# A change to a kernel

A Trainium2 kernel in Tile for eight cores. Each change is traced through the code before it is run; then its result is given, and at the end why.

## The inputs

From the reference program:

~~~python
D_MODEL = 1024
BATCH = 1
SEQ = 1024
DEPTH = 1
HEAD_DIM = 64
A_HEADS = 8
A_WIDTH = A_HEADS * HEAD_DIM
B_HEADS = 8
B_WIDTH = B_HEADS * HEAD_DIM
B_KV = 2
B_HPG = B_HEADS // B_KV
KV_W = B_KV * HEAD_DIM
N_GATES = B_HEADS * 3
CHUNK = 128
L_CMP = 32
STRIDE_CMP = 16
CMP_HIDDEN = 256
L_SEL = 64
N_SEL = 16
WIN = 512
Q_BLOCK = 128
ROPE_THETA = 10000.0
N_GROUPS = 4
EXPERTS_PER_GROUP = 4
N_EXPERTS = N_GROUPS * EXPERTS_PER_GROUP
TOP_K_IN_GROUP = 2
D_FF_EXPERT = 512
D_PLE = 256
EPS = 1e-6
NEG = -1e30
FORCE = 1e6
OFF_Q = 2 * A_WIDTH
OFF_KV = OFF_Q + B_WIDTH
OFF_GATE = OFF_KV + 6 * KV_W
D_IN = OFF_GATE + N_GATES
kernel_name = 'hymba_gmlp_nsa_hiermoe_ple'
~~~

The reference program's inputs, by name, type and shape, before any split over the cores:

~~~text
x: bfloat16 [1, 1024, 1024]
p: bfloat16 [1, 1, 1024, 256]
norm_mix: bfloat16 [1, 1024]
w_in: bfloat16 [1, 1024, 2328]
gmlp_v_norm: bfloat16 [1, 512]
gmlp_w_s: bfloat16 [1, 8, 128, 128]
gmlp_b_s: bfloat16 [1, 8, 128]
cmp_pe_k: bfloat16 [1, 32, 64]
cmp_w1_k: bfloat16 [1, 2048, 256]
cmp_w2_k: bfloat16 [1, 256, 64]
cmp_pe_v: bfloat16 [1, 32, 64]
cmp_w1_v: bfloat16 [1, 2048, 256]
cmp_w2_v: bfloat16 [1, 256, 64]
out_norm_a: bfloat16 [1, 512]
out_norm_b: bfloat16 [1, 512]
w_o: bfloat16 [1, 1024, 1024]
norm_moe: bfloat16 [1, 1024]
router_group: bfloat16 [1, 1024, 4]
router_expert: bfloat16 [1, 1024, 16]
moe_w_gate: bfloat16 [1, 16, 1024, 512]
moe_w_up: bfloat16 [1, 16, 1024, 512]
moe_w_down: bfloat16 [1, 16, 512, 1024]
norm_ple: bfloat16 [1, 1024]
w_ple_proj: bfloat16 [1, 256, 1024]
w_ple_gate: bfloat16 [1, 1024, 1024]
norm_final: bfloat16 [1024]
~~~

## The kernel

This version passes the check below. Parts that the changes do not touch are left out, as marked.

~~~python
import contextlib
import numpy as np
import ml_dtypes
import concourse.bass as bass
from concourse import mybir
F32 = mybir.dt.float32
F16 = mybir.dt.float16
BF = mybir.dt.bfloat16
I32 = mybir.dt.int32
U32 = mybir.dt.uint32
ACT = mybir.ActivationFunctionType
ALU = mybir.AluOpType
AX = mybir.AxisListType
GROUPS = [list(range(8))]
EPS = 1e-6
# ... lines 16 to 26 left out
def _consts():
    P = 128
    ident = np.eye(P, dtype=np.float32)
# ... lines 30 to 35 left out
    f16 = {"ident": ident, "identP": np.concatenate([ident[:, 0::2], ident[:, 1::2]], 1),
           "iota": np.broadcast_to(np.arange(P), (P, P))}
    bf = {}
    bf["tril"] = (k <= q).astype(np.float32)
# ... lines 40 to 45 left out
    f32 = {"ident": ident}
# ... lines 47 to 58 left out
def kernel(tc, ins, outs):
    nc = tc.nc
    ccs, (c16, o16), (cbf, obf), (c32, o32) = _consts()
    pid = nc.sync.partition_id()
    dcs = nc.inline_tensor(ccs, name="constcs")
    d16 = nc.inline_tensor(c16, name="const16")
    dbf = nc.inline_tensor(cbf, name="constbf")
# ... lines 66 to 71 left out
    did = nc.inline_tensor(c32, name="const32")
    es = contextlib.ExitStack()
    with es:
        sb = es.enter_context(tc.sbuf_pool(name="sb", bufs=1))
        wk = es.enter_context(tc.sbuf_pool(name="wk", bufs=2))
        ps = es.enter_context(tc.psum_pool(name="ps", bufs=1))
        dr = es.enter_context(tc.tile_pool(name="dr", bufs=1, space=bass.MemoryType.DRAM))
        def psA(dt=F32, shape=(128, 1024)):
            return ps.tile(list(shape), dt, tag="A", name="psA", bufs=2)
        def psT(dt=F16, shape=(128, 8, 128)):
            return ps.tile(list(shape), dt, tag="T", name="psT", bufs=2)
        def psO(dt=F32, shape=(128, 512)):
            return ps.tile(list(shape), dt, tag="O", name="psO", bufs=2)
        mh = sb.tile([128, 4], F32, name="mh")
        nc.gpsimd.memset(mh[:], -0.5)
        mh1 = sb.tile([128, 2], F32, name="mh1")
        nc.gpsimd.memset(mh1[:], -1.0)
        def rstd(dst, src):
            nc.vector.tensor_scalar_add(dst, src, EPS)
            nc.gpsimd.tensor_tensor(dst, dst, mh[:, 0:dst.shape[1]], ALU.pow)
        def ld(**kw):
            return tc.keep_in_program_order(nc.sync.dma_start(**kw))
        xb = sb.tile([128, 1024], BF, name="xb")
        K16 = sb.tile([128, c16.shape[1]], F16, name="K16")
        KB = sb.tile([128, cbf.shape[1]], BF, name="KB")
        K32 = sb.tile([128, c32.shape[1]], F32, name="K32")
        cst = sb.tile([128, 128], F16, name="cst")
        gmix = sb.tile([128, 8], BF, name="gmix")
        w_in = ins["w_in"][0].rearrange("(p k) c -> p k c", k=8)
        wkv = sb.tile([128, 8, 792], BF, name="wkv", tag="W1")
        wq = sb.tile([128, 8, 512], BF, name="wq", tag="X5")
        wuv = sb.tile([128, 2, 8, 512], BF, name="wuv", tag="W3")
        wu, wv = wuv[:, 0], wuv[:, 1]
        w1t = sb.tile([128, 2, 16, 256], BF, name="w1t", tag="W2")
        w1k, w1v = w1t[:, 0], w1t[:, 1]
        w1 = {"k": w1k, "v": w1v}
        def k32(n):
            o, w = o32[n]
            return K32[:, o:o + w]
# ... lines 111 to 113 left out
        def kb(n):
            o, w = obf[n]
            return KB[:, o:o + w]
        ld(out=xb[:], in_=ins["x"][0])
        idm = sb.tile([128, 384], BF, name="idm")
        identb, maskC, maskW = idm[:, 0:128], idm[:, 128:256], idm[:, 256:384]
        ld(out=idm[:], in_=dib[:, :])
        ld(out=K16[:], in_=d16[:, :])
        ld(out=gmix[:], in_=ins["norm_mix"][0].rearrange("(p k) -> p k", k=8))
        for h in range(2):
            ld(out=wq[:, 4 * h:4 * h + 4], in_=w_in[:, 4 * h:4 * h + 4, 1024:1536])
        ld(out=cst[:], in_=dcs[bass.ds(pid * 128, 128), :])
        for h in range(2):
            ld(out=wkv[:, 4 * h:4 * h + 4, 0:512], in_=w_in[:, 4 * h:4 * h + 4, 1536:2048])
        ld(out=wkv[:, :, 512:792], in_=w_in[:, :, 2048:2328])
        peT = sb.tile([128, 2, 128], BF, name="peT")
        nc.gpsimd.memset(peT[:], 0.0)
        ld(out=w1k, in_=ins["cmp_w1_k"][0].rearrange("(l p) h -> p l h", p=128))
        for a, kv in enumerate("kv"):
            ld(out=peT[0:16, a], in_=ins["cmp_pe_" + kv][0].rearrange("(l two) d -> l (two d)", two=2))
        w2 = sb.tile([128, 2, 2, 128], BF, name="w2")
        nc.gpsimd.memset(w2[:], 0.0)
        def gate(*aps):
            with tc.issue_after(cc.last_trigger.ins):
                for ap in aps:
                    nc.gpsimd.memset(ap, 0.0)
        wz = sb.tile([128, 512], BF, name="wz")
        nc.vector.memset(wz[:], 0.0)
        def warm(n):
            pz0 = psO()
# ... lines 144 to 147 left out
        rsx = sb.tile([128, 2], F32, name="rsx")
        gm32 = sb.tile([128, 8], F32, name="gm32")
        nc.vector.tensor_copy(gm32[:], gmix[:])
        pt = psT(BF)
        for k in range(8):
            nc.tensor.transpose(pt[:, k], xb[:, k::8], identb)
        xT = sb.tile([128, 8, 128], F16, name="xT", tag="Y4")
        nc.vector.tensor_mul(xT[:], pt[:], gm32[:, :, None].to_broadcast([128, 8, 128]))
        junk = wk.tile([128, 1024], BF, name="junk", bufs=1)
        nc.scalar.activation(junk[:], xb[:], ACT.Square, scale=1.0 / 32.0, accum_out=ssx[:])
        rstd(rsx[:, 0:1], ssx[:])
        nc.vector.tensor_scalar_mul(rsx[:, 1:2], rsx[:, 0:1], 0.5)
        cst2 = sb.tile([128, 128], F32, name="cst2")
        warm(8)
        def proj(out, w, lo, n):
            for k in range(8):
                nc.tensor.matmul(out, lhsT=xT[:, k], rhs=w[:, k, lo:lo + n], start=(k == 0), stop=(k == 7))
        def rope(out, z, H, tag, dup=False):
            t1 = wk.tile([128, H, 64], F16, name="t1" + tag, bufs=1)
            t2 = wk.tile([128, H, 64], F16, name="t2" + tag, bufs=1)
            nc.vector.tensor_mul(t1[:], z, cst2[:, None, 0:64].to_broadcast([128, H, 64]))
            nc.vector.tensor_mul(t2[:, :, 0:32], z[:, :, 32:64], cst2[:, None, 64:96].to_broadcast([128, H, 32]))
            nc.vector.tensor_mul(t2[:, :, 32:64], z[:, :, 0:32], cst2[:, None, 96:128].to_broadcast([128, H, 32]))
            if dup:
                nc.vector.tensor_add(out, t1[:, :, None, :].to_broadcast([128, H, 2, 64]),
                                     t2[:, :, None, :].to_broadcast([128, H, 2, 64]))
            else:
                nc.vector.tensor_add(out, t1[:], t2[:])
        kskw = sb.tile([128, 2, 2, 64], F16, name="kskw")
        kcvc = sb.tile([128, 2, 2, 64], F16, name="kcvc")
        vvS = sb.tile([128, 8, 131], F16, name="vvS")
        kkS = sb.tile([128, 8, 128], F16, name="kkS", tag="Y1")
        q2S = sb.tile([128, 8, 2, 128], F16, name="q2S", tag="X4")
        abS = sb.tile([128, 8, 64], F16, name="abS")
        vv = sb.tile([128, 8, 131], F16, name="vv")
        kk = sb.tile([128, 8, 128], F16, name="kk", tag="Y2")
        q2 = sb.tile([128, 8, 2, 128], F16, name="q2", tag="X6")
        ab = sb.tile([128, 8, 64], F16, name="ab")
        ob = sb.tile([128, 8, 64], F16, name="ob")
# ... lines 187 to 193 left out
        cc = c1.enter_context(tc.collective(replica_groups=GROUPS, sems=10, shared_outs=[
            kk[:], vv[:], q2[:], ab[:], ob[:], ohA[:], cbA[:], WoA[:], hnD[:]]))
        sems = list(cc.sems)
        def a2a(dst, src):
            sem = sems.pop()
            cc.remote_dma_broadcast_einops(dst, src, remote_sem=sem, rearrange="R p S f -> S p R f")
            cc.wait_inc(sem, 16, acquire=[dst])
        def allg(dst, src, out=None):
            sem = sems.pop()
            cc.remote_dma_broadcast_einops(dst, src, remote_sem=sem, repeat="R p f -> S p R f")
# ... lines 204 to 206 left out
        nc.vector.tensor_scalar_mul(cst2[:], cst[:], rsx[:, 0:1])
        pk = psA()
        proj(pk[:, 0:512], wkv, 0, 512)
        with tc.high_priority():
            qd = sb.tile([128, 8, 2, 64], F16, name="qd", tag="Z1")
            rope(qd[:], pq[:, 0:512].rearrange("p (h d) -> p h d", h=8), 8, "q", dup=True)
            ptq = psT()
            for h in range(8):
                nc.tensor.transpose(ptq[:, h], qd[:, h].rearrange("p a d -> p (a d)"), k16("ident"))
            nc.scalar.activation(q2S[0:64, :, 0], ptq[0:64], ACT.Copy, scale=0.125)
            nc.vector.tensor_scalar_mul(q2S[64:128, :, 1], ptq[64:128], 0.125)
            a2a(q2[:].rearrange("p s a t -> p s (a t)"), q2S[:].rearrange("p s a t -> p s (a t)"))
        def spread(z):
            return z.rearrange("p (g d) -> p g d", g=2)[:, :, None, :].to_broadcast([128, 2, 4, 64])
        def vslot(lo, hi):
            return vvS[:, :, lo:hi].rearrange("p (g r) d -> p g r d", g=2)
        with tc.high_priority():
            rope(kskw[:, :, 0], pk[:, 256:384].rearrange("p (g d) -> p g d", g=2), 2, "a")
            proj(pk[:, 512:792], wkv, 512, 280)
            rope(kskw[:, :, 1], pk[:, 512:640].rearrange("p (g d) -> p g d", g=2), 2, "b")
            nc.scalar.activation(vslot(0, 64), spread(pk[:, 384:512]), ACT.Copy, scale=rsx[:, 0:1])
            pt = psT()
            for g in range(2):
                nc.tensor.transpose(pt[:, g], kskw[:, g].rearrange("p a d -> p (a d)"), k16("ident"))
            nc.scalar.copy(kkS[:, 0:4], pt[:, 0, None, :].to_broadcast([128, 4, 128]))
            nc.vector.tensor_copy(kkS[:, 4:8], pt[:, 1, None, :].to_broadcast([128, 4, 128]))
            a2a(kk[:], kkS[:])
            nc.scalar.activation(vslot(64, 128), spread(pk[:, 640:768]), ACT.Copy, scale=rsx[:, 0:1])
# ... lines 235 to 242 stand in the diff
        bsr = sb.tile([128, 128], BF, name="bsr")
# ... lines 244 to 249 stand in the diff
        for a in range(2):
            for g in range(2):
                for par in range(2):
                    nc.tensor.matmul(pc[64 * par:64 * par + 64, a, g], lhsT=kcvc[:, a, g],
                                     rhs=k16("identP")[:, 64 * par:64 * par + 64], start=True, stop=True)
        xs_ = sb.tile([128, 2, 8, 18], F16, name="xs_")
        for a in range(2):
            nc.vector.tensor_copy(xs_[:, a, :, 0:16].rearrange("p l (g s) -> p g s l", g=2),
                                  pc[:, a].rearrange("p g (s l) -> p g s l", l=8))
        ptp = psT(BF, (128, 2, 128))
        for a in range(2):
            nc.tensor.transpose(ptp[:, a], peT[:, a], identb)
# ... lines 262 to 264 left out
        bc = sb.tile([128, 2, 2], F32, name="bc")
        for a, kv in enumerate("kv"):
            ph = psO(F32, (128, 2, 2, 18))
# ... lines 268 to 270 left out
                        nc.tensor.matmul(ph[:, b, hh], lhsT=w1[kv][:, b * 8 + l, hh * 128:(hh + 1) * 128],
                                         rhs=xs_[:, a, l], start=(l == 0), stop=(l == 7))
            nc.vector.tensor_copy(bc[:, a], ph[:, 0, :, 16])
            nc.vector.tensor_add(bc[:, a], bc[:, a], ph[:, 1, :, 17])
            for g in range(2):
                nc.vector.tensor_copy(
                    abS[:, 4 * g:4 * g + 4, 32 * a:32 * a + 32].rearrange("p r (c s) -> p r c s", s=8),
                    ph[:, :, :, 8 * g:8 * g + 8].rearrange("p b h s -> p (b h) s")[:, None].to_broadcast([128, 4, 4, 8]))
        a2a(ab[:], abS[:])
        wor = sb.tile([128, 2, 4, 1024], BF, name="wor", tag="W5")
        wgu = sb.tile([128, 2, 16, 8, 64], BF, name="wgu")
        gate(wuv[0:1, 0, 0, 0:1], wuv[0:1, 1, 0, 0:1])
# ... lines 283 to 315 stand in the diff
        nc.gpsimd.memset(vcp[:], 0.0)
        class Pinned:
            def __init__(self, eng):
                self.eng = eng
# ... lines 320 to 449 stand in the diff
            S = psA()
            nm = wk.tile([128, 1], F32, name="nms")
            w = (i + 1) * 128
            qi = q2[:, i, 0]
            for c in range(0, w, 512):
                cw = min(512, w - c)
                last = c + cw == w
                te.matmul(S[:, c:c + cw], lhsT=qi, rhs=kk[:, c // 128:(c + cw) // 128].rearrange("p a t -> p (a t)"),
                                 start=True, stop=not last)
                if last:
                    te.matmul(S[:, w - 128:w], lhsT=identb, rhs=maskC, start=False, stop=True)
            ve.tensor_reduce(nm[:], S[:, 0:w], AX.X, ALU.max, negate=True)
            P = wk.tile([128, 1024], F16, name="Psel", bufs=3)
            std[i] = den = wk.tile([128, 1], F32, name="den", bufs=3)
            ae.activation(P[:, 0:w], S[:, 0:w], ACT.Exp, bias=nm[:], accum_out=den[:])
            st[("sel", i)] = (P, list(range(i + 1)), 1, 0)
        def s_win(i):
            S = psA()
            nm = wk.tile([128, 2], F32, name="nmw")
            j0 = max(0, i - 4)
            js = list(range(j0, i + 1))
            w = len(js) * 128
            te.matmul(S[:, 0:128], lhsT=q2[:, i, 0], rhs=kcp[:], start=True, stop=False)
            te.matmul(S[:, 0:128], lhsT=identb, rhs=kb("maskP")[:, i * 128:(i + 1) * 128], start=False, stop=True)
            c = 0
            qi = q2[:, i, 1]
            while c < w:
                cw = min(384 if c == 0 else 512, w - c)
                last = c + cw == w
                far = i >= 4 and c == 0
                te.matmul(S[:, 128 + c:128 + c + cw], lhsT=qi,
                                 rhs=kk[:, j0 + c // 128:j0 + (c + cw) // 128].rearrange("p a t -> p (a t)"),
                                 start=True, stop=not (last or far))
                if far:
                    te.matmul(S[:, 128:256], lhsT=identb, rhs=maskW, start=False, stop=not last)
                if last:
                    te.matmul(S[:, w:w + 128], lhsT=identb, rhs=maskC, start=False, stop=True)
                c += cw
            ve.tensor_reduce(nm[:, 0:1], S[:, 0:128], AX.X, ALU.max, negate=True)
            ve.tensor_reduce(nm[:, 1:2], S[:, 128:128 + w], AX.X, ALU.max, negate=True)
            if i == 0:
                ve.tensor_scalar_min(nm[:, 0:1], nm[:, 0:1], 1e29)
            P = wk.tile([128, 768], F16, name="Pwin")
            st2[i] = den = wk.tile([128, 2], F32, name="den2", bufs=3)
            ae.activation(P[:, 0:128], S[:, 0:128], ACT.Exp, bias=nm[:, 0:1], accum_out=den[:, 0:1])
            ae.activation(P[:, 128:128 + w], S[:, 128:128 + w], ACT.Exp, bias=nm[:, 1:2], accum_out=den[:, 1:2])
            st[("win", i)] = (P, [-1] + js, 2, 64)
        def t_unit(kind, i):
            P, js, b, vo = st[(kind, i)]
            pt = psT()
            n = len(js)
            for a in range(n):
                te.transpose(pt[:, a], P[:, a * 128:(a + 1) * 128], k16("ident"))
            PT = wk.tile([128, 8, 128], F16, name="PT" + kind)
            if kind == "sel":
                ve.tensor_copy(PT[:, 0:n], pt[:, 0:n])
# ... lines 506 to 551 stand in the diff
        gate(wd[64:65, 0, 0:1])
        ld(out=wd[64:128], in_=ins["moe_w_down"][0].rearrange("(pr two) f d -> two f pr d", two=2)[1])
        warm(10)
        ssb = sb.tile([128, 1], F32, name="ssb")
        obv = ob[:].rearrange("p h d -> p (h d)")
        jb = wk.tile([128, 1024], BF, name="junk", bufs=1)
        h32 = sb.tile([128, 1024], F32, name="h32", tag="X6")
        hnb = sb.tile([128, 1024], BF, name="hnb", tag="Y3")
        ssh = sb.tile([128, 2], F32, name="ssh")
        rsh = sb.tile([128, 1], F32, name="rsh")
        lr = sb.tile([128, 20], F32, name="lr")
        with tc.high_priority():
            nc.scalar.activation(jb[:, 0:512], obv, ACT.Square, scale=512.0 ** -0.5, accum_out=ssb[:])
            pt = psT()
            for k in range(4):
                nc.tensor.transpose(pt[:, k], obv[:, k * 128:(k + 1) * 128], k16("ident"))
            obT = sb.tile([128, 4, 128], F16, name="obT")
            nc.vector.tensor_mul(obT[:], pt[:, 0:4], gc32[:, 1, :, None].to_broadcast([128, 4, 128]))
            rstd(ssb[:], ssb[:])
            pL = psO(F32, (128, 20))
            for k in range(4):
                for t in range(3):
                    nc.tensor.matmul(pL[:], lhsT=obT[:, k], rhs=W3[:, k, t], start=(k == 0 and t == 0), stop=(k == 3 and t == 2))
            nc.vector.scalar_tensor_tensor(lr[:], pL[:], ssb[:], lA[:], ALU.mult, ALU.add)
# ... lines 576 to 580 left out
            nc.vector.tensor_tensor_scan(gs[:], k32("one")[:, 0:4], ge[:], 0.0, ALU.mult, ALU.add)
            oh = sb.tile([128, 4], BF, name="oh")
            nc.vector.scalar_tensor_tensor(oh[:], gs[:], 1.5, ge[:], ALU.is_lt, ALU.mult)
            allg(ohA[:, 0:8], oh[:], ohA[:])
            warm(3)
            for half in range(2):
                sl = slice(half * 512, (half + 1) * 512)
                pH = psA(F32, (128, 512))
                for k in range(4):
                    nc.tensor.matmul(pH[:], lhsT=obT[:, k], rhs=wor[:, 1, k, sl], start=(k == 0), stop=(k == 3))
                nc.vector.scalar_tensor_tensor(h32[:, sl], pH[:], ssb[:], hA[:, sl], ALU.mult, ALU.add)
                (nc.gpsimd, nc.vector)[half].tensor_mul(hnb[:, sl], h32[:, sl], gmb[:, sl])
            allg(hnD[:].rearrange("(r p) d -> p r d", p=128), hnb[:], hnD[:])
        for half in range(2):
            sl = slice(half * 512, (half + 1) * 512)
            nc.scalar.activation(jb[:, sl], h32[:, sl], ACT.Square, scale=1.0 / 32.0, accum_out=ssh[:, half:half + 1])
        nc.vector.tensor_scalar(rsh[:], ssh[:, 0:1], ssh[:, 1:2], EPS, ALU.add, ALU.add)
        with tc.issue_after(cc.last_trigger.ins):
            nc.gpsimd.tensor_tensor(rsh[:], rsh[:], mh[:, 0:1], ALU.pow)
        wpg = sb.tile([128, 8, 1024], BF, name="wpg", tag="W1")
        with tc.high_priority():
            pR = psO(F32, (128, 9, 4))
            nc.tensor.matmul(pR[:], lhsT=kb("U"), rhs=ohA[:], start=True, stop=False)
            for r in range(8):
                nc.tensor.matmul(pR[:, r + 1:9], lhsT=kb("ones"), rhs=ohA[:, r:r + 1].to_broadcast([128, 8 - r, 4]),
                                 start=False, stop=(r == 7))
            cmp = sb.tile([128, 4, 8], F32, name="cmp")
            nc.vector.tensor_tensor(cmp[:], pR[:, 8, :, None].to_broadcast([128, 4, 8]),
                                    k32("m128")[:, None, :].to_broadcast([128, 4, 8]), ALU.is_gt)
# ... lines 610 to 613 left out
            nc.vector.tensor_tensor_scan(cs[:], k32("one"), nt[:], 0.0, ALU.mult, ALU.add)
            sl4 = sb.tile([128, 8, 4], F32, name="sl4")
            nc.vector.scalar_tensor_tensor(sl4[:], cs[:, None, 0:4].to_broadcast([128, 8, 4]), 128.0, pR[:, 0:8],
                                           ALU.mult, ALU.add)
            nc.vector.tensor_mul(sl4[:], sl4[:], ohA[:, 0:8])
            slot = sb.tile([128, 8], F32, name="slot")
# ... lines 620 to 627 left out
            J = sb.tile([128, 8, NT], F16, name="J")
            nc.vector.tensor_tensor(J[:], k32("i128")[:, None, :].to_broadcast([128, 8, NT]),
                                    sf[:, 1, :, None].to_broadcast([128, 8, NT]), ALU.is_equal)
            Jt = sb.tile([128, 8, NT], F16, name="Jt")
            nc.vector.tensor_tensor(Jt[:], J[:], k32("tok1")[:, :, None].to_broadcast([128, 8, NT]), ALU.mult)
            Ap = sb.tile([128, 8, 128], F16, name="Ap")
            pI = psO(F32, (128, NT))
# ... lines 635 to 641 left out
        with tc.issue_after(lastd.ins):
# ... lines 643 to 647 left out
        nc.scalar.activation(eg[:], lg[:, 0:4], ACT.Exp, bias=ngm[:], accum_out=sg_[:])
        pen = sb.tile([128, 4], F32, name="pen")
        nc.vector.tensor_scalar(pen[:], oh[:], 1.0, 1e30, ALU.subtract, ALU.mult)
        lm = sb.tile([128, 4, 4], F32, name="lm")
        nc.vector.tensor_tensor(lm[:], lg[:, 4:20].rearrange("p (a b) -> p a b", a=4),
                                pen[:, :, None].to_broadcast([128, 4, 4]), ALU.add)
# ... lines 654 to 662 left out
        nc.vector.scalar_tensor_tensor(cm[:], lmf, m8[:, 1:2], ee[:], ALU.is_ge, ALU.mult, accum_out=s2[:])
        nc.vector.tensor_mul(s2[:], s2[:], sg_[:])
        nc.vector.reciprocal(s2[:], s2[:])
# ... lines 666 to 668 left out
        nc.vector.tensor_scalar(cb[:, 0:4], c4[:], s2[:], rsh[:], ALU.mult, ALU.mult)
# ... lines 670 to 675 left out
        nc.vector.tensor_tensor(gcmp[:], k32("iota11")[:, :, None].to_broadcast([128, NT, 3]),
                                cs[:, None, 1:4].to_broadcast([128, NT, 3]), ALU.is_ge)
# ... lines 678 to 682 left out
        nc.vector.tensor_scalar(pad[:], pI[:], 0.5, 5000.0, ALU.is_lt, ALU.mult)
        ids = sb.tile([128, NT], U32, name="ids")
        nc.vector.scalar_tensor_tensor(ids[:], pI[:], 1.0, pad[:], ALU.subtract, ALU.add)
        Cp = sb.tile([128, 8, 5, NT], F16, name="Cp", tag="Z2")
        nc.vector.tensor_tensor(Cp[:], J[:, :, None, :].to_broadcast([128, 8, 5, NT]),
                                cbA[:, :, :, None].to_broadcast([128, 8, 5, NT]), ALU.mult)
        pC = psO(F32, (128, 5, NT))
# ... lines 690 to 697 left out
        wpgv = ins["w_ple_gate"][0].rearrange("(k p) c -> p k c", p=128)
# ... lines 699 to 702 left out
        def prefetch(j, g):
            if j in (2, 3, 4, 5):
                k = 2 * (j - 2)
                after(g, wpg[0:1, k, 0:1])
                ld(out=wpg[:, k:k + 2], in_=wpgv[:, k:k + 2])
            elif j == 6:
                after(g, wpp[0:1, 0, 0:1], pown[0:1, 0:1], gplb[0:1, 0:1], gfb[0:1, 0:1])
                ld(out=wpp[:], in_=ins["w_ple_proj"][0].rearrange("(a p) c -> p a c", p=128))
                ld(out=pown[:], in_=ins["p"][0, 0])
                ld(out=gplb[:], in_=ins["norm_ple"][0:1, :].to_broadcast([128, 1024]))
                ld(out=gfb[:], in_=ins["norm_final"][None, :].to_broadcast([128, 1024]))
        yD = dr.tile([1024, 1024], BF, name="yD")
        tl = {}
        def m_in(j):
            xs = wk.tile([128, 1024], BF, name="xs", tag="Psel", bufs=3)
            g = nc.gpsimd.indirect_dma_start(out=xs[:], out_offset=None, in_=hnD[:],
                                             in_offset=bass.IndirectOffsetOnAxis(ap=idg[:, j:j + 1], axis=0))
            prefetch(j, g.ins)
            tl["xs", j] = xs
        def m_t(j):
            xs = tl["xs", j]
            pt = psT(BF)
            for k in range(8):
                nc.tensor.transpose(pt[:, k], xs[:, k::8], identb)
            xg = wk.tile([128, 8, 128], BF, name="xg", tag="PTsel")
            nc.scalar.copy(xg[:, 0:4], pt[:, 0:4])
            nc.vector.tensor_copy(xg[:, 4:8], pt[:, 4:8])
            tl["xg", j] = xg
        def m_up(j):
            with tc.issue_after(tl["last"].ins):
                tl["gr", j] = gr = nc.tensor.value_load(gji[0:1, j:j + 1], min_val=0, max_val=3)
            xg = tl["xg", j]
            p1 = psO(F32, (128, 2, 4, 64))
            for k in range(8):
                m = nc.tensor.matmul(p1[:], lhsT=xg[:, k], rhs=wgu[:, :, bass.ds(gr * 4, 4), k, :], start=(k == 0), stop=(k == 7))
            tl["last"] = m
            sg = wk.tile([128, 4, 64], F32, name="sg")
            nc.scalar.activation(sg[:], p1[:, 0], ACT.Silu, scale=cS[:, 4, j:j + 1])
            uc = wk.tile([128, 4, 64], F32, name="uc")
            nc.vector.tensor_mul(uc[:], p1[:, 1], cS[:, 0:4, j, None].to_broadcast([128, 4, 64]))
            hd = wk.tile([128, 4, 64], BF, name="hd")
            nc.vector.tensor_mul(hd[:], uc[:], sg[:])
            tl["hd", j] = hd
        def m_down(j):
            gr = tl["gr", j]
            pt = psT(BF, (128, 2, 128))
            hdf = tl["hd", j][:].rearrange("p a b -> p (a b)")
            for a in range(2):
                nc.tensor.transpose(pt[:, a], hdf[:, a * 128:(a + 1) * 128], identb)
            hd_T = wk.tile([128, 2, 128], BF, name="hd_T")
            nc.scalar.copy(hd_T[:], pt[:])
            ys = wk.tile([128, 1024], BF, name="ys", tag="PTwin")
            py = psA()
            for half in range(2):
                sl = slice(half * 512, (half + 1) * 512)
                for a in range(2):
                    m = nc.tensor.matmul(py[:, sl], lhsT=hd_T[:, a],
                                         rhs=wd[:, bass.ds(gr * 2 + a, 1), sl].rearrange("p a b -> p (a b)"),
                                         start=(a == 0), stop=(a == 1))
            tl["last"] = m
            nc.scalar.copy(ys[:, 0:512], py[:, 0:512])
            nc.vector.tensor_copy(ys[:, 512:1024], py[:, 512:1024])
            nc.gpsimd.indirect_dma_start(out=yD[:], out_offset=bass.IndirectOffsetOnAxis(ap=ids[:, j:j + 1], axis=0),
# ... lines 766 to 778 left out
        pq = psT(BF, (128, 2, 128))
# ... lines 780 to 782 left out
        nc.scalar.copy(pTt[:], pq[:])
        ppj = sb.tile([128, 1024], BF, name="ppj", tag="X4")
        for half in range(2):
            sl = slice(half * 512, (half + 1) * 512)
            pp = psO()
            for a in range(2):
                nc.tensor.matmul(pp[:], lhsT=pTt[:, a], rhs=wpp[:, a, sl], start=(a == 0), stop=(a == 1))
            nc.scalar.copy(ppj[:, sl], pp[:])
        warm(14)
        yr = sb.tile([128, 2, 8, 512], BF, name="yr", tag="W3")
        fA = sb.tile([128, 8, 1024], BF, name="fA", tag="W5")
        with tc.collective(replica_groups=GROUPS, shared_outs=[yr[:], fA[:]], sems=3) as cc:
            r0, r1, r2 = cc.sems
            for half, rs_ in ((0, r0), (1, r1)):
                cc.remote_dma_broadcast_einops(
                    yr[:, half], yD[:, half * 512:(half + 1) * 512].rearrange("(s p) d -> p s d", p=128),
                    remote_sem=rs_, rearrange="R p S f -> S p R f")
                cc.wait_inc(rs_, 16, acquire=[yr[:, half]])
            h2 = sb.tile([128, 1024], F32, name="h2", tag="X1")
            hb = sb.tile([128, 1024], BF, name="hb", tag="Y1")
# ... lines 803 to 805 left out
            j2 = wk.tile([128, 1024], BF, name="junk", bufs=1)
            pg = psA()
            for half in range(2):
                sl = slice(half * 512, (half + 1) * 512)
                py = psO()
# ... lines 811 to 815 left out
                pt = psT(BF, (128, 4, 128))
# ... lines 817 to 829 left out
            for half in range(2):
                sl = slice(half * 512, (half + 1) * 512)
# ... lines 832 to 842 left out
~~~

## The check

Each version is built for the chip and then run in the instruction-level simulator with its race detector on. The run must end, and the outputs must be finite and agree with the reference within bounds. A version can fail by a data race, a semaphore race, a deadlock, NaN or inf, wrong values, a read of memory that it has not written, or a refusal by the build. The simulator fills memory that was never written with NaN and refuses most reads of bytes that still belong to an earlier tile. Tile gives a tile its slot at its first write; tiles of one tag take their slots in the order in which the code first writes them, while other ready work may be reordered; a deadlock over slots is found when the kernel is built. The race detector takes semaphore waits and drains, with what follows from them, as order. Queue order serves between TensorE's matmuls and transposes, except in the row-tile case below; on another engine it does not order a compute instruction's write after an earlier compute instruction's read, whatever the distance. It also counts as data races, when nothing orders them, two engines on one PSUM bank and 32-partition quadrant, reads included; two matmuls from different row tiles of one tiling mode into one bank and quadrant; and two Pool instructions in which different Q7 cores both read or both write the same 16 partitions, the cores being counted from each operand's start partition. A wait on an engine's compute instruction covers its earlier compute instructions. Most reads of SBUF or PSUM bytes last written under another tensor's name are refused, padding included.

## Change 1, to the kernel above

~~~diff
--- before.py
+++ after.py
@@ -235,8 +235,7 @@
             nc.scalar.activation(vvS[:, :, 128:131], pk[:, 768:792].rearrange("p (h t) -> p h t", t=3), ACT.Tanh, scale=rsx[:, 1:2])
             nc.vector.tensor_scalar(vvS[:, :, 128:131], vvS[:, :, 128:131], 0.5, 0.5, ALU.mult, ALU.add)
             a2a(vv[:], vvS[:])
-        gate(KB[0:1, 0:1], w1v[0:1, 0, 0:1])
-        ld(out=KB[:], in_=dbf[:, :])
+        gate(w1v[0:1, 0, 0:1])
         ld(out=w1v, in_=ins["cmp_w1_v"][0].rearrange("(l p) h -> p l h", p=128))
         for a, kv in enumerate("kv"):
             ld(out=w2[:, a, :, 0:64], in_=ins["cmp_w2_" + kv][0].rearrange("(a p) d -> p a d", p=128))
@@ -244,6 +243,16 @@
         nc.gpsimd.memset(bsr[:], 0.0)
         gvb = sb.tile([128, 512], BF, name="gvb")
         wsr = sb.tile([128, 8, 128], BF, name="wsr", tag="Y5")
+        gmoe = sb.tile([128, 8], BF, name="gmoe")
+        rr = sb.tile([128, 8, 20], BF, name="rr")
+        woh = sb.tile([128, 1024], BF, name="woh", tag="Z1")
+        nc.gpsimd.memset(woh[64:128], 0.0)
+        ld(out=KB[:], in_=dbf[:, :])
+        ld(out=rr[:, :, 0:4], in_=ins["router_group"][0].rearrange("(k p) e -> p k e", p=128))
+        ld(out=rr[:, :, 4:20], in_=ins["router_expert"][0].rearrange("(k p) e -> p k e", p=128))
+        ld(out=gmoe[:], in_=ins["norm_moe"][0].rearrange("(k p) -> p k", p=128))
+        ld(out=woh[0:64], in_=ins["w_o"][0, bass.ds(pid * 64 + 512, 64), :])
+        ld(out=wsr[:], in_=ins["gmlp_w_s"][0].rearrange("h t s -> t h s"))
         nc.scalar.activation(kcvc[:, 1], pk[:, 128:256].rearrange("p (g d) -> p g d", g=2), ACT.Copy, scale=rsx[:, 0:1])
         rope(kcvc[:, 0], pk[:, 0:128].rearrange("p (g d) -> p g d", g=2), 2, "a")
         pc = psO(F32, (128, 2, 2, 64))
@@ -283,33 +292,21 @@
         ld(out=wv, in_=w_in[:, :, 512:1024])
         ld(out=wu, in_=w_in[:, :, 0:512])
         ld(out=gvb[:], in_=ins["gmlp_v_norm"][0:1, :].to_broadcast([128, 512]))
-        ld(out=wsr[:], in_=ins["gmlp_w_s"][0].rearrange("h t s -> t h s"))
         E8 = sb.tile([128, 512], BF, name="E8")
         ld(out=E8[:], in_=de8[:, :])
         ld(out=bsr[0:8], in_=ins["gmlp_b_s"][0])
+        ld(out=K32[:], in_=did[:, :])
         gcat = sb.tile([128, 2, 4], BF, name="gcat")
         for a, nm in enumerate("ab"):
             pat = ("(p k) -> p k", "(k p) -> p k")[a]
             ld(out=gcat[:, a], in_=ins["out_norm_" + nm][0].rearrange(pat, k=4))
             pat = ("(p k) c -> p k c", "(k p) c -> p k c")[a]
             ld(out=wor[:, a], in_=ins["w_o"][0, 512 * a:512 * a + 512, :].rearrange(pat, k=4))
-        ld(out=K32[:], in_=did[:, :])
-        gmoe = sb.tile([128, 8], BF, name="gmoe")
-        ld(out=gmoe[:], in_=ins["norm_moe"][0].rearrange("(k p) -> p k", p=128))
         gmb = sb.tile([128, 1024], BF, name="gmb")
         ld(out=gmb[:], in_=ins["norm_moe"][0:1, :].to_broadcast([128, 1024]))
-        rr = sb.tile([128, 8, 20], BF, name="rr")
-        ld(out=rr[:, :, 0:4], in_=ins["router_group"][0].rearrange("(k p) e -> p k e", p=128))
-        ld(out=rr[:, :, 4:20], in_=ins["router_expert"][0].rearrange("(k p) e -> p k e", p=128))
-        woh = sb.tile([128, 1024], BF, name="woh", tag="Z1")
-        nc.gpsimd.memset(woh[64:128], 0.0)
-        ld(out=woh[0:64], in_=ins["w_o"][0, bass.ds(pid * 64 + 512, 64), :])
         for e in range(16):
             ld(out=wgu[:, 0, e], in_=ins["moe_w_gate"][0, e].rearrange("(p k) f -> p k f", k=8))
             ld(out=wgu[:, 1, e], in_=ins["moe_w_up"][0, e].rearrange("(p k) f -> p k f", k=8))
-        gc32 = sb.tile([128, 2, 4], F32, name="gc32")
-        gmo32 = sb.tile([128, 8], F32, name="gmo32")
-        rr32 = sb.tile([128, 8, 20], F32, name="rr32")
         kcp = sb.tile([128, 128], F16, name="kcp")
         vcp = sb.tile([128, 64], F16, name="vcp")
         nc.gpsimd.memset(kcp[:], 0.0)
@@ -320,130 +317,154 @@
             def __getattr__(self, name):
                 f = getattr(self.eng, name)
                 return lambda *a, **k: tc.keep_in_program_order(f(*a, **k))
-        te, ae, ve = nc.tensor, nc.scalar, nc.vector
+        te, ae, ve, ge_ = Pinned(nc.tensor), Pinned(nc.scalar), Pinned(nc.vector), Pinned(nc.gpsimd)
         GC = float(np.sqrt(2.0 / np.pi))
-        def gelu2(out, x, t):
-            nc.gpsimd.tensor_mul(t, x, x)
-            nc.gpsimd.tensor_scalar(t, t, 0.044715, 1.0, ALU.mult, ALU.add)
-            nc.gpsimd.tensor_mul(t, t, x)
-            nc.scalar.activation(t, t, ACT.Tanh, scale=GC)
-            nc.gpsimd.tensor_scalar_add(t, t, 1.0)
-            nc.gpsimd.tensor_mul(out, t, x)
-        def compressed():
-            abc = sb.tile([128, 8, 64], F16, name="abc")
-            nc.vector.tensor_copy(abc[:].rearrange("p c (r s) -> p c r s", s=8), ab[:].rearrange("p r (c s) -> p c r s", s=8))
-            hh_ = sb.tile([128, 2, 2, 63], F32, name="hh_")
+        G = {}
+        abc = sb.tile([128, 8, 64], F16, name="abc")
+        hh_ = sb.tile([128, 2, 2, 63], F32, name="hh_")
+        h2_ = sb.tile([128, 2, 2, 63], F32, name="h2_")
+        gg = sb.tile([128, 2, 2, 128], F16, name="gg")
+        nc.gpsimd.memset(gg[:], 0.0)
+        vug = sb.tile([128, 2, 512], F32, name="vug", tag="X2")
+        vg, ug = vug[:, 0], vug[:, 1]
+        tuv = sb.tile([128, 2, 512], F32, name="tuv", tag="X4")
+        ssv = sb.tile([128, 2], F32, name="ssv")
+        oaT = sb.tile([128, 4, 128], F16, name="oaT")
+        wsT = sb.tile([128, 8, 128], BF, name="wsT")
+        wsm = sb.tile([128, 8, 128], BF, name="wsm", tag="Y3")
+        gc32 = sb.tile([128, 2, 4], F32, name="gc32")
+        gmo32 = sb.tile([128, 8], F32, name="gmo32")
+        rr32 = sb.tile([128, 8, 20], F32, name="rr32")
+        vn = sb.tile([128, 512], F16, name="vn")
+        oa = sb.tile([128, 512], F32, name="oa")
+        oan = sb.tile([128, 512], F16, name="oan")
+        woT = sb.tile([128, 8, 64], F32, name="woT", tag="Y1")
+        W3 = sb.tile([128, 4, 3, 20], BF, name="W3t")
+        lA = sb.tile([128, 20], F32, name="lA")
+        wow = sb.tile([128, 20], F32, name="wow")
+        rem = sb.tile([128, 4, 20], F32, name="rem")
+        def pool_prep():
+            ge_.tensor_copy(gmo32[:], gmoe[:])
+            for k in range(8):
+                ge_.tensor_scalar_mul(rr32[:, k], rr[:, k], gmo32[:, k:k + 1])
+            ge_.tensor_mul(wsm[:], wsr[:], kb("tril")[:, None, :].to_broadcast([128, 8, 128]))
+        def c_copy():
+            ve.tensor_copy(abc[:].rearrange("p c (r s) -> p c r s", s=8), ab[:].rearrange("p r (c s) -> p c r s", s=8))
+        def c_add():
             av = abc[:].rearrange("p (a b h) w -> p a b h w", a=2, b=2)
-            nc.vector.tensor_tensor(hh_[:], av[:, :, 0, :, 0:63], av[:, :, 1, :, 1:64], ALU.add)
-            nc.vector.tensor_tensor(hh_[:], hh_[:], bc[:, :, :, None].to_broadcast([128, 2, 2, 63]), ALU.add)
-            gg = sb.tile([128, 2, 2, 128], F16, name="gg")
-            nc.gpsimd.memset(gg[:], 0.0)
-            h2_ = sb.tile([128, 2, 2, 63], F32, name="h2_")
-            gelu2(gg[:, :, :, 0:63], hh_[:], h2_[:])
-            po = psT(F32, (128, 512))
+            ve.tensor_tensor(hh_[:], av[:, :, 0, :, 0:63], av[:, :, 1, :, 1:64], ALU.add)
+        def c_bias():
+            ve.tensor_tensor(hh_[:], hh_[:], bc[:, :, :, None].to_broadcast([128, 2, 2, 63]), ALU.add)
+        def c_sq():
+            ae.activation(h2_[:], hh_[:], ACT.Square)
+        def c_poly():
+            ve.tensor_scalar(h2_[:], h2_[:], 0.044715, 1.0, ALU.mult, ALU.add)
+            ve.tensor_mul(h2_[:], h2_[:], hh_[:])
+        def c_tanh():
+            ae.activation(h2_[:], h2_[:], ACT.Tanh, scale=GC)
+        def c_g():
+            ve.scalar_tensor_tensor(gg[:, :, :, 0:63], h2_[:], 1.0, hh_[:], ALU.add, ALU.mult)
+        def c_mm():
+            G["c"] = po = psT(F32, (128, 512))
             for hh in range(2):
                 te.matmul(po[:, 0:128], lhsT=w2[:, 0, hh], rhs=gg[:, 0, hh], start=(hh == 0), stop=(hh == 1))
             for hh in range(2):
                 te.matmul(po[:, 128:192], lhsT=gg[:, 1, hh], rhs=w2[:, 1, hh, 0:64], start=(hh == 0), stop=(hh == 1))
-            nc.vector.tensor_scalar_mul(kcp[:], po[:, 0:128], 0.5)
-            nc.vector.tensor_scalar_mul(vcp[:], po[:, 128:192], 0.5)
-        vug = sb.tile([128, 2, 512], F32, name="vug", tag="X2")
-        vg, ug = vug[:, 0], vug[:, 1]
-        ssv = sb.tile([128, 2], F32, name="ssv")
-        oaT = sb.tile([128, 4, 128], F16, name="oaT")
-        wsT = sb.tile([128, 8, 128], BF, name="wsT")
-        wsm = sb.tile([128, 8, 128], BF, name="wsm", tag="Y3")
-        nc.gpsimd.tensor_mul(wsm[:], wsr[:], kb("tril")[:, None, :].to_broadcast([128, 8, 128]))
-        gt1 = sb.tile([128, 512], F32, name="gt1", tag="X4")
-        def gm_in(w, g):
-            pz = psT(F32, (128, 512))
+        def c_out():
+            ve.tensor_scalar_mul(kcp[:], G["c"][:, 0:128], 0.5)
+            ve.tensor_scalar_mul(vcp[:], G["c"][:, 128:192], 0.5)
+        def uv_mm(j):
+            w = (wv, wu)[j]
+            G[j] = pz = psT(F32, (128, 512))
             for k in range(8):
                 te.matmul(pz[:], lhsT=xT[:, k], rhs=w[:, k], start=(k == 0), stop=(k == 7))
-            ae.activation(g, pz[:], ACT.Copy, scale=rsx[:, 0:1])
-            gelu2(g, g, gt1[:])
-        def gm_w():
-            pw = psT(BF)
+        def uv_in(j):
+            ae.activation(tuv[:, j], G[j][:], ACT.Square, scale=rsx[:, 0:1])
+            ae.activation(vug[:, j], G[j][:], ACT.Copy, scale=rsx[:, 0:1])
+            ge_.tensor_scalar(tuv[:, j], tuv[:, j], 0.044715, 1.0, ALU.mult, ALU.add)
+            ge_.tensor_mul(tuv[:, j], tuv[:, j], vug[:, j])
+        def uv_tanh(j):
+            ae.activation(tuv[:, j], tuv[:, j], ACT.Tanh, scale=GC)
+        def uv_g(j):
+            ve.scalar_tensor_tensor(vug[:, j], tuv[:, j], 1.0, vug[:, j], ALU.add, ALU.mult)
+        def sq(src, j, scale):
+            jv = wk.tile([128, 1024], BF, name="junk", bufs=1)
+            ae.activation(jv[:, 0:512], src, ACT.Square, scale=scale, accum_out=ssv[:, j:j + 1])
+        def rs(j):
+            ve.tensor_scalar_add(ssv[:, j:j + 1], ssv[:, j:j + 1], EPS)
+            ge_.tensor_tensor(ssv[:, j:j + 1], ssv[:, j:j + 1], mh[:, 0:1], ALU.pow)
+        def v_sq():
+            sq(vg, 0, 0.5 * 512.0 ** -0.5)
+            ge_.tensor_mul(tuv[:, 0], vg, gvb[:])
+        def v_n():
+            ve.tensor_scalar(vn[:], tuv[:, 0], ssv[:, 0:1], 0.5, ALU.mult, ALU.mult)
+        def ws_t():
+            G["w"] = pw = psT(BF)
             for h in range(8):
                 te.transpose(pw[:, h], wsm[:, h], identb)
-            ae.copy(wsT[:], pw[:])
-        def gm_v():
-            jv = wk.tile([128, 1024], BF, name="junk", bufs=1)
-            ae.activation(jv[:, 0:512], vg, ACT.Square, scale=0.5 * 512.0 ** -0.5, accum_out=ssv[:, 0:1])
-            rstd(ssv[:, 0:1], ssv[:, 0:1])
-            vn = sb.tile([128, 512], F16, name="vn")
-            nc.gpsimd.tensor_mul(vg, vg, gvb[:])
-            nc.gpsimd.tensor_scalar(vn[:], vg, ssv[:, 0:1], 0.5, ALU.mult, ALU.mult)
-            gmlp["vn"] = vn
-        def gm_mix():
-            vn = gmlp["vn"]
-            pm = psT(F32, (128, 512))
+        def ws_c():
+            ae.copy(wsT[:], G["w"][:])
+        def mix():
+            G["m"] = pm = psT(F32, (128, 512))
             te.matmul(pm[:], lhsT=bsr[:], rhs=E8[:], start=True, stop=False)
             for h in range(8):
                 te.matmul(pm[:, 64 * h:64 * h + 64], lhsT=wsT[:, h], rhs=vn[:, 64 * h:64 * h + 64], start=False, stop=(h == 7))
-            gmlp["oa"] = oa = sb.tile([128, 512], F32, name="oa")
-            ve.scalar_tensor_tensor(oa[:], pm[:], 0.5, ug, ALU.mult, ALU.mult)
-        def gm_n():
-            oa = gmlp["oa"]
-            jv = wk.tile([128, 1024], BF, name="junk", bufs=1)
-            ae.activation(jv[:, 0:512], oa[:], ACT.Square, scale=512.0 ** -0.5, accum_out=ssv[:, 1:2])
-            rstd(ssv[:, 1:2], ssv[:, 1:2])
-            gmlp["oan"] = oan = sb.tile([128, 512], F16, name="oan")
-            nc.gpsimd.tensor_scalar_mul(oan[:], oa[:], ssv[:, 1:2])
-            nc.gpsimd.tensor_copy(gc32[:], gcat[:])
-        def gm_o():
-            oan = gmlp["oan"]
-            pt = psT()
+        def oa_():
+            ve.scalar_tensor_tensor(oa[:], G["m"][:], 0.5, ug, ALU.mult, ALU.mult)
+        def oa_n():
+            ve.tensor_scalar_mul(oan[:], oa[:], ssv[:, 1:2])
+            ge_.tensor_copy(gc32[:], gcat[:])
+        def oa_t():
+            G["o"] = pt = psT()
             for k in range(4):
                 te.transpose(pt[:, k], oan[:, k::4], k16("ident"))
-            ve.tensor_mul(oaT[:], pt[:, 0:4], gc32[:, 0, :, None].to_broadcast([128, 4, 128]))
-        hA = sb.tile([128, 1024], F32, name="hA", tag="X4")
-        def gm_p(half):
+        def oa_c():
+            ve.tensor_mul(oaT[:], G["o"][:, 0:4], gc32[:, 0, :, None].to_broadcast([128, 4, 128]))
+        def hA_mm(half):
+            if half == 0:
+                G["hA"] = sb.tile([128, 1024], F32, name="hA", tag="X4")
+                G["hT"] = sb.tile([128, 8, 128], F32, name="hT", tag="X2")
             sl = slice(half * 512, (half + 1) * 512)
-            pH = psT(F32, (128, 512))
+            G["p", half] = pH = psT(F32, (128, 512))
             for k in range(4):
                 te.matmul(pH[:], lhsT=oaT[:, k], rhs=wor[:, 0, k, sl], start=(k == 0), stop=False)
             te.matmul(pH[:], lhsT=identb, rhs=xb[:, sl], start=False, stop=True)
-            ae.copy(hA[:, sl], pH[:])
-        W3 = sb.tile([128, 4, 3, 20], BF, name="W3t")
-        lA = sb.tile([128, 20], F32, name="lA")
-        hT = sb.tile([128, 8, 128], F32, name="hT", tag="X2")
-        def wo_r():
-            nc.gpsimd.tensor_copy(gmo32[:], gmoe[:])
+        def hA_c(half):
+            (ae.copy, ve.tensor_copy)[half](G["hA"][:, half * 512:(half + 1) * 512], G["p", half][:])
+        def hA_t(half):
+            G["t", half] = pT = psT(F32, (128, 4, 128))
+            for k in range(4):
+                te.transpose(pT[:, k], G["hA"][:, half * 512 + k * 128:half * 512 + (k + 1) * 128], k32("ident"))
+        def hA_tc(half):
+            (ve.tensor_copy, ae.copy)[half](G["hT"][:, 4 * half:4 * half + 4], G["t", half][:])
+        def hA_r():
+            G["r"] = pL = psT(F32, (128, 20))
             for k in range(8):
-                nc.gpsimd.tensor_scalar_mul(rr32[:, k], rr[:, k], gmo32[:, k:k + 1])
-            pt = psT(BF)
+                te.matmul(pL[:], lhsT=G["hT"][:, k], rhs=rr32[:, k], start=(k == 0), stop=(k == 7))
+        def lA_c():
+            ve.tensor_copy(lA[:], G["r"][:])
+        def wo_t():
+            G["wt"] = pt = psT(BF)
             for k in range(8):
                 te.transpose(pt[:, k], woh[:, k * 128:(k + 1) * 128], identb)
-            woT = sb.tile([128, 8, 64], F32, name="woT", tag="Y1")
-            ae.copy(woT[:], pt[:, :, 0:64])
-            pw = psT(F32, (128, 20))
+        def wo_c():
+            ae.copy(woT[:], G["wt"][:, :, 0:64])
+        def wo_r():
+            G["wr"] = pw = psT(F32, (128, 20))
             for half in range(2):
                 for k in range(8):
                     te.matmul(pw[64 * half:64 * half + 64], lhsT=woT[:, k], rhs=rr32[:, k], start=(k == 0), stop=(k == 7))
-            wow = sb.tile([128, 20], F32, name="wow")
-            ve.tensor_copy(wow[:], pw[:])
+        def wo_s():
+            ve.tensor_copy(wow[:], G["wr"][:])
             allg(WoA[:], wow[:])
-            rem = sb.tile([128, 4, 20], F32, name="rem")
+        def wo_3():
             for b in (0, 64):
                 src = WoA[b:b + 64, b // 64::2, :]
                 for t in range(3):
-                    nc.gpsimd.tensor_copy(W3[b:b + 64, :, t], src)
+                    ge_.tensor_copy(W3[b:b + 64, :, t], src)
                     if t < 2:
-                        nc.gpsimd.tensor_sub(rem[b:b + 64], src, W3[b:b + 64, :, t])
+                        ge_.tensor_sub(rem[b:b + 64], src, W3[b:b + 64, :, t])
                         src = rem[b:b + 64]
-        def hA_t(half):
-            pT = psT(F32, (128, 4, 128))
-            for k in range(4):
-                te.transpose(pT[:, k], hA[:, half * 512 + k * 128:half * 512 + (k + 1) * 128], k32("ident"))
-            if half == 0:
-                ve.tensor_copy(hT[:, 0:4], pT[:])
-            else:
-                ae.copy(hT[:, 4:8], pT[:])
-        def hA_r():
-            pL = psT(F32, (128, 20))
-            for k in range(8):
-                te.matmul(pL[:], lhsT=hT[:, k], rhs=rr32[:, k], start=(k == 0), stop=(k == 7))
-            ve.tensor_copy(lA[:], pL[:])
         obS = sb.tile([128, 8, 64], F16, name="obS")
         st, std, st2 = {}, {}, {}
         def s_sel(i):
@@ -506,46 +527,66 @@
             else:
                 ae.copy(PT[:, 0:n], pt[:, 0:n])
             st[("pt", kind, i)] = PT
-        def co_of(i, lo, hi):
-            co = wk.tile([128, hi - lo], F32, name="co%d" % lo)
-            d = (std if lo else st2)[i]
-            nc.gpsimd.tensor_scalar_max(d[:], d[:], 1e-30)
-            nc.gpsimd.tensor_tensor(d[:], d[:], mh1[:, 0:hi - lo], ALU.pow)
-            nc.gpsimd.tensor_mul(co[:], vv[:, i, 129:130] if lo else vv[:, i, 128:131:2], d[:])
-            return co
         wsl = sb.tile([128, 8, 64], F16, name="wsl", tag="Z3")
+        def clamp(kind, i):
+            d = (std if kind == "sel" else st2)[i]
+            ve.tensor_scalar_max(d[:], d[:], 1e-30)
+        def ratio(kind, i):
+            d = (std if kind == "sel" else st2)[i]
+            ve.reciprocal(d[:], d[:])
         def v_unit(kind, i):
             P, js, b, vo = st[(kind, i)]
             PT = st[("pt", kind, i)]
-            po = psO(F32, (128, 2, 64))
+            st["po"] = po = psO(F32, (128, 2, 64))
             m = len(js)
             if kind == "sel":
                 for a in range(m):
                     te.matmul(po[:, 0], lhsT=PT[:, a], rhs=vv[:, js[a], vo:vo + 64], start=(a == 0), stop=(a == m - 1))
-                ve.tensor_scalar_mul(wsl[:, i], po[:, 0], co_of(i, 1, 2)[:])
             else:
                 te.matmul(po[:, 0], lhsT=PT[:, 0], rhs=vcp[:], start=True, stop=True)
                 for a in range(1, m):
                     te.matmul(po[:, 1], lhsT=PT[:, a], rhs=vv[:, js[a], vo:vo + 64], start=(a == 1), stop=(a == m - 1))
-                co = co_of(i, 0, 2)
+        def e_unit(kind, i):
+            po = st["po"]
+            if kind == "sel":
+                ve.scalar_tensor_tensor(wsl[:, i], po[:, 0], std[i][:], vv[:, i, 129:130].to_broadcast([128, 64]), ALU.mult, ALU.mult)
+            else:
+                co = wk.tile([128, 2], F32, name="co")
+                ve.tensor_mul(co[:], vv[:, i, 128:131:2], st2[i][:])
                 w1_ = wk.tile([128, 64], F32, name="w1_")
                 ve.scalar_tensor_tensor(w1_[:], po[:, 0], co[:, 0:1], wsl[:, i], ALU.mult, ALU.add)
                 ve.scalar_tensor_tensor(obS[:, i], po[:, 1], co[:, 1:2], w1_[:], ALU.mult, ALU.add)
-        gmlp = {}
         A, B = "sel", "win"
         units = [(A, i) for i in range(7, -1, -1)] + [(B, i) for i in range(7, -1, -1)]
-        fill = {2: compressed, 4: lambda: gm_in(wv, vg), 6: gm_w, 7: lambda: gm_in(wu, ug), 8: gm_v, 10: gm_mix,
-                11: gm_n, 12: wo_r, 13: gm_o, 14: lambda: gm_p(0), 15: lambda: gm_p(1), 16: lambda: hA_t(0),
-                17: lambda: (hA_t(1), hA_r())}
-        for s in range(len(units) + 2):
-            if s < len(units):
+        N = len(units)
+        fill = {6: [pool_prep], 9: [wo_t], 11: [wo_c], 13: [c_copy, ws_t], 14: [c_add], 15: [c_bias, ws_c], 16: [c_sq, wo_r],
+                18: [c_poly], 19: [c_tanh, wo_s], 20: [c_g], 21: [c_mm], 23: [c_out, lambda: uv_mm(0)],
+                25: [lambda: uv_in(0)], 26: [lambda: uv_mm(1)], 28: [lambda: uv_in(1)], 30: [lambda: uv_tanh(0)],
+                32: [lambda: uv_g(0)], 33: [v_sq, lambda: uv_tanh(1)], 34: [lambda: rs(0)], 35: [lambda: uv_g(1)],
+                37: [v_n], 38: [mix], 40: [oa_], 41: [lambda: sq(oa[:], 1, 512.0 ** -0.5)], 42: [lambda: rs(1), wo_3], 44: [oa_n],
+                45: [oa_t], 46: [oa_c], 47: [lambda: hA_mm(0)], 48: [lambda: hA_mm(1), lambda: hA_c(0)],
+                49: [lambda: hA_c(1), lambda: hA_t(0)], 50: [lambda: hA_t(1), lambda: hA_tc(0)], 51: [lambda: hA_tc(1)],
+                54: [hA_r], 55: [lA_c]}
+        def hook(h):
+            for f in fill.get(h, ()):
+                f()
+        LT, LV = 2, 3
+        for s in range(N + LV):
+            if s < N:
                 (s_sel if units[s][0] == A else s_win)(units[s][1])
-            if 0 < s <= len(units):
-                t_unit(*units[s - 1])
-            if s > 1:
-                v_unit(*units[s - 2])
-            if s in fill:
-                fill[s]()
+            hook(3 * s)
+            if LT <= s < N + LT:
+                clamp(*units[s - LT])
+                t_unit(*units[s - LT])
+                ratio(*units[s - LT])
+            hook(3 * s + 1)
+            if s >= LV:
+                v_unit(*units[s - LV])
+                e_unit(*units[s - LV])
+            hook(3 * s + 2)
+        for h in range(3 * (N + LV), 60):
+            hook(h)
+        hA = G["hA"]
         wd = sb.tile([128, 8, 1024], BF, name="wd", tag="W2")
         ld(out=wd[0:64], in_=ins["moe_w_down"][0].rearrange("(pr two) f d -> two f pr d", two=2)[0])
         a2a(ob[:], obS[:])
~~~

### Trace

1. Hunk by hunk, no judgement.
- 235: the gate on `KB` goes; `KB` is loaded later.
- 244: `gmoe`, `rr`, `woh` (tag Z1), `wsr` (Y5) are declared and loaded earlier, and the Pool memset of `woh[64:128]` moves up.
- 283: the old loads go, `K32` moves up, and `gc32`, `gmo32`, `rr32` are declared later.
- 320: `te, ae, ve, ge_` become `Pinned`. `gelu2`, `compressed` and the `gm_*` functions become many small stages. `tuv` takes X4 (4096 B), `vug` and `hT` stay on X2, `hA` stays on X4, `woT` stays on Y1. PSUM tag T is held in `G` across hooks.
- 506: `co_of` becomes `clamp`, `ratio` and `e_unit`. There are three hooks per step, with `LT, LV = 2, 3`; the value stage used to run two steps behind.

2. Are the early loads safe? `woh` takes Z1 after `qd`. The readers of `qd` are the eight transposes before `ptq`, which need nothing from these loads, so the slot comes free. `KB` is written whole by `ld(out=KB[:], in_=dbf[:, :])` before the printed `kb("tril")` and `kb("maskP")` uses. `gmoe` and `rr` are loaded before `pool_prep`; `rr` is covered by columns 0:4 and 4:20. `woh` is written by the memset on 64:128 and the load on 0:64. Nothing is open here.

3. Are the shared sb tags released in time?
- X4: `q2S` is [8,2,128] F16 = 4096 B, `tuv` is 2×512×4 = 4096 B, and `hA` is 4096 B. The last reads of `tuv` are `v_n` (hook 37) and `uv_g(1)` (hook 35); `hA` is first written at hook 48.
- X2: `vug` is last read by `oa_` (hook 40); `hT` is first written at hook 50.
- Y1: `woT` at hook 11 waits only for the sending of `kkS`.

All are in order.

4. Can tag T (two slots) jam, now that a tile may be read several hooks after its matmuls?
- First trip: `wo_t` at hook 9 (s=3), then `t_unit` of unit 1, then `wo_c` at hook 11. Two are open, and the next allocation comes after `wo_c`.
- Middle: `c_mm` at 21, `t_unit` in s=7, `c_out` at 23, then `uv_mm(0)`.
- Last: hook 47 `hA_mm(0)`, then hook 48 `hA_mm(1)` and `hA_c(0)`. The s=16 `t_unit` takes the slot that `hA_c(0)` frees. `hA_t(0)` follows `hA_c(1)` at 49, and `hA_t(1)` at 50 takes the slot of that `t_unit`, already copied.

Two slots suffice.

5. Do the wk rings fit the longer lag? At step s, `s_*` of unit s runs first, then hook 3s, `t_unit` of unit s−2, hook 3s+1, `v_unit`/`e_unit` of unit s−3, hook 3s+2.
- `Psel` has 3 slots: unit 3's exp needs unit 0's P, transposed at step 2. Good.
- `Pwin` has wk's 2 slots: exp(s) waits for the transposes of unit s−2, which come later in the same step but on TensorE.
- `PT*` has 2 slots: unit s−4's is read at step s−1 and rewritten at step s. Good.
- `den` and `den2` have `bufs=3`, and their last read is now in `e_unit`, three steps later. The fourth allocation, at step s, therefore needs `e_unit` of unit s−3, which stands later in that same step.

6. Does that wait close a cycle in the sel half? At step 3, ScalarE's exp writes the 4th `den` and waits for `ve.scalar_tensor_tensor(wsl[:, i], ...)` of unit 0. VectorE has before it the reduce of unit 3 (from TensorE), `clamp(1)`, the PT copy of unit 1 and `ratio(1)`. None reads what ScalarE issues after exp(3). TensorE's `v_unit(0)` needs PT(0), copied at step 2. So it drains, with ScalarE waiting on VectorE inside the step. The scheme holds only while no VectorE or TensorE instruction ahead of `e_unit` in step s needs a ScalarE instruction issued after exp(s).

7. Which hooks 3s or 3s+1 break that condition, at steps where the 4th or later slot is taken? For sel these are s = 3..7.
- s=5: `c_bias` needs `c_add`; `wo_r` needs `woT` from hook 11. Fine.
- s=6: `c_poly` needs `c_sq` of step 5; `wo_s` needs TensorE. Fine.
- s=7: `c_mm` needs `c_g` of hook 20, whose tanh was at 19 in step 6. Fine.

For win, `den2` is first taken at s=8, so slots are short from s=11.
- s=11: hook 33 is `[v_sq, lambda: uv_tanh(1)]`, hook 34 is `[lambda: rs(0)]`.
- s=14: hook 42 `rs(1)` needs the `sq` of hook 41, in step 13. Fine.
- s=12, 13, 15: `v_n`, `oa_` and `oa_c` need no ScalarE work of their own step.

Only step 11 remains.

8. Follow step 11 by hand. Units 8 to 15 are win, with i = 7 down to 0.
- Unit 11 is (win, 4). `st2[i] = den = wk.tile([128, 2], F32, name="den2", bufs=3)` is the 4th after units 8, 9 and 10, so it needs the slot of unit 8 (i=7).
- Its first write is `ae.activation(P[:, 0:128], ..., accum_out=den[:, 0:1])`. That waits for the last reader of unit 8's tile: `ve.tensor_mul(co[:], vv[:, i, 128:131:2], st2[i][:])` in `e_unit(8)`, which runs in step 11 since 11 − 3 = 8.
- On ScalarE the next pinned instructions, at hook 33, begin with `sq(vg, 0, ...)`, that is `ae.activation(jv[:, 0:512], src, ACT.Square, ..., accum_out=ssv[:, j:j + 1])`. It stands behind exp(11).
- On VectorE, after the reduces of unit 11, `clamp(9)` and `ratio(9)`, hook 34 issues `ve.tensor_scalar_add(ssv[:, 0:1], ssv[:, 0:1], EPS)`. It reads the `ssv` that `sq` writes. Only afterwards comes `e_unit(8)`.

The chain is: exp(11) → slot held until `e_unit(8)` → VectorE order behind `rs(0)`'s add → data from `sq` → ScalarE order behind exp(11). It closes on itself.

9. Could the scheduler escape by reordering? All four links are fixed: `ae` and `ve` both go through `tc.keep_in_program_order(f(*a, **k))`, the slot order of one tag follows the code, and the read of `ssv` is a true dependence. Before the change, `te, ae, ve` were the plain engines and the value stage ran at `units[s - 2]`, so three slots were enough. The Trainium skill's PSUM page says the ScalarE and VectorE queues are strict FIFO, so the chip would not step past the wait either.

10. Remaining places, briefly. `vv[:, i, 129:130].to_broadcast([128, 64])` is a legal SBUF input beside a PSUM one. Pool touches only SBUF in `pool_prep`, `uv_in`, `rs`, `oa_n` and `wo_3`. The 0.5 gelu factors are kept: `c_out` 0.5, `v_n` 0.5, `oa_` 0.5. `gg` is zeroed before `c_g`. No value fault shows.

11. Weighing: the cycle at step 11 exists on every schedule that respects the pinned order, and the slot allocation of the build should meet it before anything runs. The forecast is a deadlock over the fourth `den2` slot. The doubt left is how strictly `keep_in_program_order` binds each engine, whose code is not printed.

Verdict before the run: it deadlocks (chance of passing: 12 in 100).

### Result

The version deadlocked.

~~~text
concourse.bass_interp.DeadlockException: Deadlock detected!
Tile den2_822 (needed by I-823, InstActivation from kernel.py::319) is waiting for a slot of tag 'den2' (without tag= or offset=, a tile's tag is its name) of pool 'wk' (bufs=3); all of that tag's slots are held by den2_725, den2_764, den2_792.
If the tiles on a line above must be live at the same time, raise bufs= for their tag or give some of them another tag.
Core 0, ins I-824, InstActivation from kernel.py::319 deadlocked waiting for instruction I-823, InstActivation from kernel.py::319 to start in instruction I-824
Core 0, ins I-826, InstActivation from kernel.py::319 deadlocked waiting for instruction I-824, InstActivation from kernel.py::319 to start in instruction I-826
Core 0, ins I-853, InstTensorScalarPtr from kernel.py::3
~~~

## Trying a fix

Step 8 of the trace found it: den2_822 is the tile of unit 11 (win, 4), and den2_725, den2_764 and den2_792 are units 8, 9 and 10. I-823 is its first exp, with I-824 and I-826 queued behind. A lag of three needs four slots.

~~~diff
--- before.py
+++ after.py
@@ -512,5 +512,5 @@
                 ve.tensor_scalar_min(nm[:, 0:1], nm[:, 0:1], 1e29)
             P = wk.tile([128, 768], F16, name="Pwin")
-            st2[i] = den = wk.tile([128, 2], F32, name="den2", bufs=3)
+            st2[i] = den = wk.tile([128, 2], F32, name="den2", bufs=4)
             ae.activation(P[:, 0:128], S[:, 0:128], ACT.Exp, bias=nm[:, 0:1], accum_out=den[:, 0:1])
             ae.activation(P[:, 128:128 + w], S[:, 128:128 + w], ACT.Exp, bias=nm[:, 1:2], accum_out=den[:, 1:2])
~~~

With four slots exp(s) waits for e_unit(s-4), issued one step earlier, so the add in rs(0) can wait for sq without closing a ring. The den ring was passed before the message. The extra slot is small, and one co tag replaces co0 and co1, so space should hold. Recounting Pwin, PTwin and tag T shows no other cycle. The main risk is a race or a value fault that the build stop hid. Chance of passing: 82 in 100.

The patched version passed the check.

The pass confirms that the fourth `den2` slot opens the ring; the patched version was not run on a chip. It cures the fault for the check and gives up one small slot. "A lag of three needs four slots" is false as a rule: `den` keeps `bufs=3` at that lag and passes. By the code, moving `rs(0)` to hook 35, behind `e_unit(8)`, would also open the ring; no run tested that.

## Why change 1 failed

The rule is that slots of one tag go in code order, and that under pinned engines nothing queued ahead of the freeing read may need work queued behind the write that waits for the slot. It comes from the check's statement on slots, the `Pinned` lines and the message. Before the change, the value stage two steps behind at `units[s - 2]` and the unpinned engines protected these lines.

On a chip. The build stops while the instructions are being ordered, so no program exists and nothing reaches a chip.

The trace in hindsight. The forecast was right, and by the real cause; step 8 decided it. One detail is false: step 1 says that `wsr` is declared earlier, but its declaration is an unchanged line and only its load moved up; the forecast does not rest on it. Recounted: unit 11 is the fourth `den2` tile; hooks 33 and 34 belong to step 11; hook 41 falls in step 13, ahead of exp(14).

Step 7 lists neither step 4 nor `ws_c`, and step 3 is argued only in step 6; that the message names `den2`, not `den`, agrees with the clearing of the sel half. So does the patched version, which passes with `den` left at three slots. Step 9 rested on how `keep_in_program_order` binds, which is not printed; the chain of blocked activations shows the order holding on ScalarE. The printed message is cut off before it says what I-853 waits for, so it does not show the VectorE link directly, though the pass of the patched version agrees with it. The trace named no second fault, and none showed once the ring was open.

To carry over. When a change delays a stage or pins an engine's order, recount for each tile the distance from first write to last read against `bufs`. If the freeing read stands behind the new write in the code, look for any instruction queued before that read that needs work queued behind that write.
